# A change to a kernel

A Trainium2 kernel in raw Bass. Each change is traced through the code before it is run; then its result is given, and at the end why.

## The inputs

From the reference program:

~~~python
D_MODEL = 1024
BATCH = 1
SEQ = 128
DEPTH = 2
DEC_BATCH = 1
DEC_SEQ = 512
PAST_LEN = 128
GRID_W = 64
N_BRANCH = 4
BR_W = 512
H_A = 4
DK_A = 128
DV_A = 128
CHUNK = 64
CONV_K = 3
HY_BANDS = 16
HY_EMB = 1 + 2 * HY_BANDS
HY_FF = 64
H_C = 4
DH_C = 128
WIN_R = 8
WIN_C = 16
H_D = 4
DQK_D = 64
DV_D = 128
Q_BLOCK = 128
ROPE_BASE = 10000.0
EPS = 1e-6
N_A = 4 * BR_W + 4 * H_A
N_B = 4 * BR_W
N_C = 4 * BR_W
N_D = 4 * BR_W
N_IN = N_A + N_B + N_C + N_D
kernel_name = 'hybrid_prefix_diffusion_trunk_step'
~~~

The reference program's inputs, by name, type and shape:

~~~text
x_prompt: float32 [1, 128, 1024]
x_sample: float32 [1, 512, 1024]
state_gdn: float32 [1, 2, 2, 4, 128, 128]
cache_nat_kv: float32 [1, 2, 2, 4, 128, 128]
cache_diff_kv: float32 [1, 2, 2, 4, 128, 128]
c: float32 [1, 1024]
c_ctx: float32 [1024]
w_mod: float32 [2, 1024, 3072]
b_mod: float32 [2, 3072]
g_pre: float32 [2, 1024]
g_post: float32 [2, 1024]
w_in: float32 [2, 1024, 8208]
gdn_conv: float32 [2, 3, 1536]
gdn_a_log: float32 [2, 2, 4]
gdn_dt_bias: float32 [2, 2, 4]
gdn_norm: float32 [2, 128]
hy_conv: float32 [2, 3, 1536]
hy_w1: float32 [2, 33, 64]
hy_b1: float32 [2, 64]
hy_w2: float32 [2, 64, 64]
hy_b2: float32 [2, 64]
hy_w3: float32 [2, 64, 1024]
hy_b3: float32 [2, 1024]
hy_decay: float32 [2, 1024]
hy_skip: float32 [2, 2, 512]
nat_rpb: float32 [2, 4, 15, 31]
diff_lam: float32 [2, 4, 64]
diff_norm: float32 [2, 128]
w_branch: float32 [2, 4, 512, 1024]
w_merge: float32 [2, 1024, 4096]
b_merge: float32 [2, 4096]
w_out: float32 [2, 1024, 1024]
~~~

## The kernel

This version passes the check below. Parts that the changes do not touch are left out, as marked.

~~~python
import concourse.bass as bass
from concourse import mybir
from contextlib import ExitStack
import math
import numpy as np
DEPTH, D, NT, SAMPLE, PROMPT = 2, 1024, 640, 512, 128
TILES, KT, HEADS, W = 5, 8, 4, 128
GRID_W, WIN_R, WIN_C = 64, 8, 16
BANDS, HY_EMB, HY_FF = 16, 33, 64
EPS = 1e-6
LEVELS = 7
SP1 = NT + 1
# ... lines 13 to 18 stand in the diff
SPLIT_BLOCKS = 4 * BRANCH_BLOCKS + OUT_BLOCKS
RAW_BLOCKS = MOD_BLOCKS + SPLIT_BLOCKS
# ... lines 21 to 24 left out
def program(nc, I, O):
# ... lines 26 to 28 left out
    with ctx:
        def sb(name, shape, dt=f32):
            return ctx.enter_context(nc.sbuf_tensor(name, [shape[0], int(np.prod(shape[1:]))], dt))
        def view(t, *dims, at=0):
            n = int(np.prod(dims))
            names = "abcd"[:len(dims)]
            return t[:, at:at + n].rearrange(
                "p (" + " ".join(names) + ") -> p " + " ".join(names),
# ... lines 37 to 44 stand in the diff
        y_hi, y_lo = view(y_hi_t, HEADS, NT), view(y_lo_t, HEADS, NT)
        merged_t = sb("merged", [128, KT, NT])
        merged = view(merged_t, KT, NT)
        tmp640 = sb("tmp640", [128, NT])
        ident, ones = sb("ident", [128, 128]), sb("ones", [128, 128])
        tri_t, strict_t = sb("tri", [128, 2, 128]), sb("strict", [128, 2, 128])
        tri, strict = view(tri_t, 2, 128), view(strict_t, 2, 128)
        level_t, level_now = sb("level", [128, LEVELS, 384], u8), sb("level_now", [128, 384], u8)
        level, level_v = view(level_t, LEVELS, 384), view(level_now, 3, 128)
        swap = sb("swap", [128, 128])
        dist = sb("dist", [128, TILES])
        neg_half = sb("neg_half", [128, 16])
        small_t = sb("small", [128, DEPTH * HEADS, NSMALL])
        small = view(small_t, DEPTH * HEADS, NSMALL)
        vecs_t = sb("vecs", [128, DEPTH, NVEC])
# ... lines 60 to 69 left out
        ab_s = sb("ab_s", [128, 10, 40])
# ... lines 71 to 88 left out
        psum_a = [ctx.enter_context(nc.psum_tensor(f"proj{i}", [128, 1024], f32)) for i in range(2)]
        M = ctx.enter_context(nc.psum_tensor("mix", [128, 2048], f32))
        passed = {n: ctx.enter_context(nc.semaphore(f"passed_{n}")) for n in ("SP", "Pool", "PE", "Activation", "DVE")}
        class Signal:
            all = []
            def __init__(self, name, per_layer, first=0, step=1):
                self.sem = ctx.enter_context(nc.semaphore(name))
                self.per, self.step = per_layer, step
                self.first = max(first, 1) if step == 1 else 0
                Signal.all.append(self)
            def at(self, layer, n):
                return layer * (self.per * self.step) + n * self.step + self.first
        def held(eng):
# ... lines 102 to 114 stand in the diff
        rope_in = [Signal(f"rope_in{i}", 1, step=16) for i in range(2)]
        consts_in = Signal("consts_in", 0, step=16)
# ... lines 117 to 119 left out
        mod_row, mod_t = Signal("mod_row", MOD_BLOCKS // 4), Signal("mod_t", 1)
# ... lines 121 to 123 left out
        x_rn = Signal("x_rn", 1)
        x_n = Signal("x_n", 1)
        xt_mm = Signal("xt_mm", KT)
        ht_raw = Signal("ht_raw", KT)
        h_ready = Signal("h_ready", KT)
# ... lines 129 to 131 left out
        gc_mm = Signal("gc_mm", 1)
# ... lines 133 to 136 left out
        hid_mm = Signal("hid_mm", 2)
        hid_arg = Signal("hid_arg", 2)
        hid_sin = Signal("hid_sin", 2)
# ... lines 140 to 161 left out
                      ("s", "mx", "p", "pn", "pt_mm", "pt"))
        Dd = attention("D", ("in0", "in1", "kv0", "kv1"), ("tr", "vt", "rope", "ss", "rn", "on", "ot", "y", "stored"),
# ... lines 164 to 170 stand in the diff
        x_back = Signal("x_back", 1, step=16)
        x_reload = Signal("x_reload", 1, step=16)
# ... lines 173 to 176 left out
        feat = pre.take(NT)[0:HY_EMB]
        hy_w12 = pre.take(2 * HY_FF)[0:HY_FF]
        hid_tmp = pre.take(2, NT)[0:HY_FF]
# ... lines 180 to 182 left out
        gate_b = end.take(2, D)
        y_cm = end.take(2, NT)
        diag = end.take(16, 128)
# ... lines 186 to 200 left out
        S = a.take(2, 128)
# ... lines 202 to 218 left out
        t1, t2 = view(tmp640, 4, 128), view(gate_sg_t, 4, 128)
# ... lines 220 to 228 left out
        d_o = c_.take(TILES, 128)
        d_sq = c_.take(NT)
        cosT, sinT = c_.take(512), c_.take(512)
        rope_tmp = c_.take(512)
# ... lines 233 to 244 stand in the diff
            eng.wait_ge(started, 1)
        block = ctx.enter_context(nc.Block())
        @block.sync
        def _(sp):
            for s in Signal.all:
                if s.per and s.first:
# ... lines 251 to 257 stand in the diff
                sp.wait_ge(hi_ready.sem, hi_ready.at(layer, 0))
# ... lines 259 to 270 stand in the diff
                    held(sp)
                    sp.wait_ge(lo_ready.sem, lo_ready.at(layer, n - RING + 1))
                    held(sp)
                    load(static % RING, src)
                for b in range(4):
                    with sp.Fori(0, HEADS) as h:
                        for s in range(UNIT):
                            stream(h * UNIT + (base(b) + s), s, I["w_in"][layer, b, h * UNIT + s, :, :])
                    with sp.Fori(0, 2) as i:
                        for s in range(6):
                            stream(i * 6 + (base(b) + HEADS * UNIT + s), s, I["w_mb"][layer, b, i * 6 + s, :, :])
                with sp.Fori(0, OUT_BLOCKS // RING) as i:
                    for s in range(RING):
                        stream(i * RING + (base(4) + s), s, I["w_out"][layer, i * RING + s, :, :])
        @block.gpsimd
        def _(pool):
            P = nc.gpsimd
            start(pool)
            for dst, src in ((ident, I["ident"]), (ones, I["ones"]), (tri_t, I["tri"]), (strict_t, I["strict"]),
                             (level_in, I["level"]), (swap, I["swap"]), (dist, I["dist"]), (small_t, I["small"]),
# ... lines 291 to 297 stand in the diff
            pool.dma_start(O["x"][SAMPLE:NT, :], I["x_prompt"]).then_inc(x_out.sem, 16)
            pool.wait_ge(x_out.sem, 32)
            pool.wait_ge(consts_in.sem, N_CONST)
            pool.wait_ge(level_cast.sem, 1)
            def power(layer, start_sig, n_wait, done_sig, cols):
                pool.wait_ge(start_sig.sem, start_sig.at(layer, n_wait))
                held(pool)
                P.tensor_tensor(stat[:, 0:cols], stat[:, 0:cols], neg_half[:, 0:cols], ALU.pow).then_inc(done_sig.sem, done_sig.step)
            with pool.Fori(0, DEPTH) as layer:
                if True:
                    pool.dma_start(lam_in[:, :], I["lam"][layer, :, :].to_broadcast([128, 256])).then_inc(layer_in2[0].sem, layer_in2[0].step)
                    pool.dma_start(ab_w[:, :], I["ab_w"][layer, :, :]).then_inc(layer_in2[1].sem, layer_in2[1].step)
                    pool.dma_start(hy_w12[0:HY_FF, :], I["w12"][layer, :, :]).then_inc(layer_in2[2].sem, layer_in2[2].step)
                    pool.dma_start(feat[:, :], I["feat"]).then_inc(layer_in2[3].sem, layer_in2[3].step)
                power(layer, x_sq, 1, x_rn, 5)
                pool.wait_ge(h_ready.sem, h_ready.at(layer, KT))
                held(pool)
                pool.wait_ge(hid_sin.sem, hid_sin.at(layer, 2))
                held(pool)
                P.memset(pad, 0.0).then_inc(pad_zero.sem, pad_zero.step)
                with pool.Fori(0, HEADS) as h:
                    it = layer * HEADS + h
                    if True:
                        pool.wait_ge(A_su.sem, A_su.at(layer, h * 5))
                        held(pool)
                        pool.dma_start(S, I["state"][layer, h, :, :].rearrange("p (a b) -> p a b", a=2)).then_inc(A_s_in.sem, A_s_in.step)
# ... lines 324 to 336 left out
                    P.drain().then_inc(A_stored.sem, A_stored.step)
                pool.wait_ge(A_y.sem, A_y.at(layer, HEADS))
                held(pool)
                for i, (dst, src) in enumerate(((F_s, "F_s"), (F_p, "F_p"), (Fi_s, "Fi_s"), (Fi_p, "Fi_p"))):
                    pool.dma_start(dst, I[src].rearrange("p (a b) -> p a b", b=dst.shape[-1]) if len(dst.shape) == 3
                                                 else I[src].rearrange("p (a b c) -> p a b c", b=6, c=128)).then_inc(B_const[i].sem, B_const[i].step)
                pool.dma_start(w3[0:65], I["w3"][layer, :, :].rearrange("p (a b) -> p a b", a=4)).then_inc(layer_in2[4].sem, layer_in2[4].step)
                pool.dma_start(dec_abs, I["decay"][layer, :, :].rearrange("o (a b) -> o a b", a=4).to_broadcast([128, 4, 256])).then_inc(layer_in2[5].sem, layer_in2[5].step)
                pool.wait_ge(B_y.sem, B_y.at(layer, HEADS))
                held(pool)
                with pool.Fori(0, HEADS) as h:
                    pool.wait_ge(C["y"].sem, C["y"].at(layer, h))
                    held(pool)
                    pool.dma_start(ctx_k, I["nat_kT"][layer, h, :, :]).then_inc(C["in0"].sem, C["in0"].step)
                    pool.dma_start(ctx_v, I["nat_v"][layer, h, :, :]).then_inc(C["in1"].sem, C["in1"].step)
                    pool.dma_start(bias, I["bias"][layer, h, :, :]).then_inc(C["in2"].sem, C["in2"].step)
# ... lines 353 to 360 left out
                    P.drain().then_inc(C["stored"].sem, C["stored"].step)
                pool.wait_ge(C["y"].sem, C["y"].at(layer, HEADS))
                held(pool)
                pool.dma_start(cosT, I["cos"]).then_inc(rope_in[0].sem, rope_in[0].step)
                pool.dma_start(sinT, I["sin"]).then_inc(rope_in[1].sem, rope_in[1].step)
                with pool.Fori(0, HEADS) as h:
                    pool.wait_ge(Dd["y"].sem, Dd["y"].at(layer, h))
                    held(pool)
                    pool.dma_start(ctx_k, I["diff_kT"][layer, h, :, :]).then_inc(Dd["in0"].sem, Dd["in0"].step)
                    pool.dma_start(ctx_v, I["diff_v"][layer, h, :, :]).then_inc(Dd["in1"].sem, Dd["in1"].step)
# ... lines 371 to 378 left out
                    P.drain().then_inc(Dd["stored"].sem, Dd["stored"].step)
# ... lines 380 to 390 left out
        def _(pe):
# ... lines 392 to 394 left out
            def mm(out, l, r, start=True, stop=True):
                return T.matmul(out, l, r, start=start, stop=stop)
# ... lines 397 to 407 left out
            def project(layer, n, p, static, pstatic, parts=None):
                pe.wait_ge(hi_ready.sem, hi_ready.at(layer, n + 1))
                pe.wait_ge(lo_ready.sem, lo_ready.at(layer, n + 1))
                pe.wait_ge(proj_taken.sem, proj_taken.at(layer, p - 1))
                args = (static, h_hi_v, h_lo_v, KT, 0, psum_a[pstatic % 2])
                if parts is None:
                    product(*args).then_inc(block_done.sem, block_done.step)
                    return None
                def piece(i):
                    last = product(*args, part=range(i * KT // parts, (i + 1) * KT // parts))
                    if i == parts - 1:
                        last.then_inc(block_done.sem, block_done.step)
                return piece
            with pe.Fori(0, DEPTH) as layer:
                if True:
                    pe.wait_ge(cond_ready.sem, 1)
                    pe.wait_ge(ytm.sem, ytm.at(layer, 0))
                    held(pe)
# ... lines 426 to 435 stand in the diff
                                last = mm(M[:, bass.ds(i * 16 + (1536 + 8 * g + 2 * s), 2)], gate_sg[0:2, g, 128 * s:128 * s + 128], ident[0:2, 0:2])
                    pe.drain().then_inc(mod_t.sem, mod_t.step)
# ... lines 438 to 441 left out
                for k in range(KT):
                    at = 1024 * (k % 2)
                    if k >= 2:
                        pe.wait_ge(ht_raw.sem, ht_raw.at(layer, k - 1))
# ... lines 446 to 462 stand in the diff
                    for j, (w, x) in enumerate(((ab_w_hi, h_hi_v), (ab_w_hi, h_lo_v), (ab_w_lo, h_hi_v))):
                        a, z = k == 0 and j == 0, k == KT - 1 and j == 2
# ... lines 465 to 479 stand in the diff
                held(pe)
                with pe.Fori(0, HEADS) as h:
# ... lines 482 to 547 left out
                    piece = unit(0, h, 5, 4)
# ... lines 549 to 573 left out
                def merge(b, y_sig):
                    pe.wait_ge(y_sig.sem, y_sig.at(layer, HEADS))
                    held(pe)
                    def pair(i, q, ahead=True):
# ... lines 578 to 582 left out
                        for s in range(2):
                            pe.wait_ge(merged_step.sem, merged_step.at(layer, step + s - 1))
                            last = product(q, y_hi, y_lo, HEADS, HEADS * s, M[:, 1024 * s:1024 * s + NT])
                            last.then_inc(*((br_mm.sem, br_mm.step) if s == 0 else (block_done.sem, block_done.step)))
# ... lines 587 to 610 left out
                with pe.Fori(0, HEADS) as h:
                    pe.wait_ge(B_y.sem, B_y.at(layer, h))
                    pe.wait_ge(merged_step.sem, merged_step.at(layer, 8))
# ... lines 614 to 621 left out
                    for r in range(2):
                        if r == 0:
                            pe.wait_ge(B_conv.sem, B_conv.at(layer, h * 3 + 1))
                            src = [B_c[:, 0, x:x + 128] for x in CONV_TILE]
                        else:
                            pe.wait_ge(B_z1.sem, B_z1.at(layer, h + 1))
                            src = [z1[:, 128 * t:128 * t + 128] for t in range(TILES)]
# ... lines 629 to 641 left out
                with pe.Fori(0, HEADS) as h:
                    unit(2, h, 2)
                    pe.wait_ge(C["y"].sem, C["y"].at(layer, h))
                    pe.wait_ge(merged_step.sem, merged_step.at(layer, 16))
                    pe.wait_ge(proj_taken.sem, proj_taken.at(layer, h * UNIT + (pbase(2) + 3)))
                    for t in range(TILES):
                        tr(M[:, 1024 + 128 * t:1152 + 128 * t], vT[:, 128 * t:128 * t + 128])
                    tr(M[:, 1664:1792], kT[:, SAMPLE:NT]).then_inc(C["tr"].sem, C["tr"].step)
                    for i in range(3):
                        pe.wait_ge(C[f"in{i}"].sem, C[f"in{i}"].at(layer, h + 1))
                    def scores(m):
# ... lines 653 to 658 left out
                        else:
                            mm(M[:, 512:640], q, kT[:, SAMPLE:NT]).then_inc(C["s"].sem, C["s"].step)
# ... lines 661 to 680 left out
                with pe.Fori(0, HEADS) as h:
                    unit(3, h, 2)
                    pe.wait_ge(Dd["y"].sem, Dd["y"].at(layer, h))
                    pe.wait_ge(merged_step.sem, merged_step.at(layer, 24))
                    pe.wait_ge(proj_taken.sem, proj_taken.at(layer, h * UNIT + (pbase(3) + 3)))
# ... lines 686 to 689 left out
                    tr(M[:, 1664:1792], kT[:, SAMPLE:NT]).then_inc(Dd["tr"].sem, Dd["tr"].step)
# ... lines 691 to 693 left out
                    pe.wait_ge(proj_taken.sem, proj_taken.at(layer, h * UNIT + (pbase(3) + 4)))
# ... lines 695 to 707 left out
                    piece = unit(3, h, 4, 4)
                    for m in range(5):
# ... lines 710 to 715 left out
                        first = 0 if m < 4 else 4
                        for t in range(first, TILES):
# ... lines 718 to 720 left out
                        for t in range(first, TILES):
                            v = ctx_v if (t == 4 and m < 4) else v_t[:, t, :]
                            last = mm(M[:, NT:NT + 128], PT[:, t, 0:128], v, t == first, t == 4)
# ... lines 724 to 729 left out
                    last.then_inc(Dd["ot"].sem, Dd["ot"].step)
                merge(3, Dd["y"])
# ... lines 732 to 738 stand in the diff
                        last = tr(M[:, 1024 * (n % 2) + 128 * t:1024 * (n % 2) + 128 * t + 128],
# ... lines 740 to 750 stand in the diff
                        back(n - 1)
                back(OUT_BLOCKS - 1)
        @block.scalar
        def _(act):
# ... lines 755 to 761 stand in the diff
            def split_hi(layer, n, static):
                r, s = static % RING, static % SPLITS
                act.wait_ge(raw_in[r].sem, raw_in[r].at(layer, raw_uses(n, static)))
                act.wait_ge(block_done.sem, block_done.at(layer, n - SPLITS + 1))
                copy(w_hi[:, s, :, :], raw[:, r, :, :]).then_inc(hi_ready.sem, hi_ready.step)
            def taken(instruction):
                instruction.then_inc(proj_taken.sem, proj_taken.step)
            act.wait_ge(x_in.sem, 2 * x_in.step)
            with act.Fori(0, DEPTH) as layer:
                def rows(g):
                    act.wait_ge(mod_mm.sem, mod_mm.at(layer, 4 * g + 4))
                    copy(gate_sg[0:2, g % 2, 0:512], M[0:2, 512 * (g % 2):512 * (g % 2) + 512]).then_inc(mod_row.sem, mod_row.step)
# ... lines 774 to 778 left out
                last.then_inc(x_ss.sem, x_ss.step)
                for g in range(3, MOD_BLOCKS // 4):
# ... lines 781 to 788 stand in the diff
                    act.wait_ge(xt_mm.sem, xt_mm.at(layer, k + 1))
                    if k >= 2:
                        act.wait_ge(h_ready.sem, h_ready.at(layer, k - 1))
                    A.activation(gate_sg[:, k % 2, 0:SAMPLE], M[:, at:at + SAMPLE], ACT.Identity,
# ... lines 793 to 803 stand in the diff
                A.activation(exp_alog[:, :], vecs[:, layer, V_ALOG:V_ALOG + 8], ACT.Exp)
# ... lines 805 to 814 stand in the diff
                    copy(pad[:, 1:1 + SAMPLE], p[:, 0:SAMPLE])
                    taken(copy(pad[:, 2 + SAMPLE:2 + NT], p[:, SAMPLE:NT]))
                def unit_hi(b, h, j):
                    split_hi(layer, h * UNIT + (base(b) + j), j)
                def head_block(b, h, j):
                    if j >= 2:
                        unit_hi(b, h, j + 2)
                    act.wait_ge(block_done.sem, block_done.at(layer, h * UNIT + (base(b) + j + 1)))
                    return psum_a[j % 2]
                with act.Fori(0, HEADS) as h:
# ... lines 825 to 833 left out
                    copy(A_tmv[:, :, 4, :], M[:, 1536:1920].rearrange("p (w c) -> p w c", w=3)).then_inc(A_tm.sem, A_tm.step)
# ... lines 835 to 839 left out
                    copy(kqT, M[:, 0:1280].rearrange("p (t j c) -> p t j c", t=5, j=2)).then_inc(A_kqt.sem, A_kqt.step)
# ... lines 841 to 843 left out
                    for d, t in groups:
                        copy(Qn[:, d, t, :], dec[:, d, t, :], -1.0).then_inc(A_qn.sem, A_qn.step)
                    with act.Fori(1, LEVELS) as lv:
                        for gi, (d, t) in enumerate(groups):
                            act.wait_ge(A_q.sem, A_q.at(layer, h * (3 * (LEVELS - 1)) + lv * 3 + (gi - 2)))
                            src = M[:, 512 * gi:512 * gi + (512 if gi < 2 else 256)].rearrange("p (d t c) -> p d t c", c=128, d=1 if gi < 2 else 2)
                            copy(Qn[:, d, t, :], src, -1.0).then_inc(A_qn.sem, A_qn.step)
                    act.wait_ge(A_wt_mm.sem, A_wt_mm.at(layer, h + 1))
                    copy(Qn[:, :, 0:4, :], M[:, 0:1024].rearrange("p (d t c) -> p d t c", d=2, t=4), -1.0).then_inc(A_wt.sem, A_wt.step)
                    for n in range(5):
                        act.wait_ge(A_va.sem, A_va.at(layer, h * 5 + (n + 1)))
                        copy(vn, M[:, 1024:1280].rearrange("p (d c) -> p d c", d=2)).then_inc(A_vn.sem, A_vn.step)
                    unit_hi(0, h, 7)
                def merge(b):
                    def pair(i, q, ahead=True):
                        n = i * 6 + (base(b) + HEADS * UNIT + 3 * q)
                        step = i * 4 + (8 * b + 2 * q)
                        for s in range(2):
                            act.wait_ge(block_done.sem, block_done.at(layer, n + s + 1))
                            act.wait_ge(merged_step.sem, merged_step.at(layer, step + s - 1))
# ... lines 864 to 878 left out
                with act.Fori(0, HEADS) as h:
# ... lines 880 to 886 left out
                    copy(Hf, M[:, 0:2048].rearrange("p (f o c) -> p f o c", f=8, o=2)).then_inc(B_h.sem, B_h.step)
                    p = head_block(1, h, 3)
                    for r in range(2):
                        act.wait_ge(B_tr.sem, B_tr.at(layer, h * 2 + (r + 1)))
                        copy(vt_b, M[:, 1024:1664].rearrange("p (t c) -> p t c", t=5)).then_inc(B_vt.sem, B_vt.step)
# ... lines 892 to 897 left out
                def evacuate(b, X_, h):
# ... lines 899 to 903 left out
                    copy(k_p, M[:, 1664:1792]).then_inc(X_["vt"].sem, X_["vt"].step)
# ... lines 905 to 908 left out
                with act.Fori(0, HEADS) as h:
# ... lines 910 to 917 left out
                    for m in range(5):
# ... lines 919 to 921 left out
                        if m < 4:
                            copy(PT[:, :, 128 * m:128 * m + 128], M[:, 1024:1664].rearrange("p (t c) -> p t c", t=5)).then_inc(C["pt"].sem, C["pt"].step)
                        else:
                            copy(PTp, M[:, 1536:1664]).then_inc(C["pt"].sem, C["pt"].step)
# ... lines 926 to 929 left out
                with act.Fori(0, HEADS) as h:
# ... lines 931 to 942 left out
                    for m in range(5):
# ... lines 944 to 947 left out
                        copy(PT[:, f:TILES, 0:128], M[:, 128 * f:NT].rearrange("p (t c) -> p t c", c=128)).then_inc(Dd["pt"].sem, Dd["pt"].step)
                        if m < 4:
                            probs(m + 1)
                    unit_hi(3, h, 6)
# ... lines 952 to 958 stand in the diff
                        act.wait_ge(yt_mm.sem, yt_mm.at(layer, n - 1))
                    taken(copy(y_cm[:, n % 2, :], psum_a[n % 2][:, 0:NT]))
                    if n < OUT_BLOCKS - 2:
                        split_hi(layer, base(4) + n + 2, n + 2)
                act.wait_ge(ytm.sem, ytm.at(layer, OUT_BLOCKS))
                held(act)
                for t in range(TILES):
                    A.drain()
                    last = A.activation(psum_a[0][:, :], y_tm[:, t, :], ACT.Square, accum_out=stat[:, t:t + 1])
                last.then_inc(y_ss.sem, y_ss.step)
        @block.vector
        def _(dve):
            V = nc.vector
# ... lines 972 to 978 stand in the diff
            def mul(out, a_, b_):
                return tt(out, a_, b_, ALU.mult)
            def add(out, a_, b_):
                return tt(out, a_, b_, ALU.add)
            def fence():
                held(dve)
                dve.drain()
# ... lines 986 to 991 left out
            def split_lo(layer, n, static):
                r, s = static % RING, static % SPLITS
                dve.wait_ge(raw_in[r].sem, raw_in[r].at(layer, raw_uses(n, static)))
                dve.wait_ge(hi_ready.sem, hi_ready.at(layer, n + 1))
                tt(w_lo[:, s, :, :], raw[:, r, :, :], w_hi[:, s, :, :].bitcast(f32), ALU.subtract).then_inc(lo_ready.sem, lo_ready.step)
            def split_y(h, sig):
# ... lines 998 to 1000 left out
                tt(y_lo[:, h, :], tmp640[:, :], y_hi[:, h, :].bitcast(f32), ALU.subtract).then_inc(sig.sem, sig.step)
# ... lines 1002 to 1011 left out
            with dve.Fori(0, DEPTH) as layer:
# ... lines 1013 to 1017 left out
                V.tensor_reduce(lam_s[:, 0:2], tmp640[:, 0:128].rearrange("p (a c) -> p a c", a=2), AX.X, ALU.add).then_inc(lam_v.sem, lam_v.step)
# ... lines 1019 to 1025 left out
                tt(lam_s[:, 4:5], lam_s[:, 3:4], lam_s[:, 2:3], ALU.subtract)
                V.tensor_scalar(lam_s[:, 5:6], vec(V_LAM), -1.0, 1.0, ALU.mult, ALU.add)
                fence()
                tt(lam_s[:, 4:5], lam_s[:, 4:5], vec(V_LAM), ALU.subtract)
# ... lines 1030 to 1034 left out
                mul(gate_post, mod[:, 16:24, :].rearrange("p k g -> p g k"), over(vec(V_POST, 8).unsqueeze(1), 2, 8)).then_inc(mod_ready.sem, mod_ready.step)
                dve.wait_ge(layer_in2[1].sem, layer_in2[1].at(layer, 1))
# ... lines 1037 to 1051 stand in the diff
                    V.tensor_scalar(turns, x, 1.0 / (2 * math.pi), MAGIC, ALU.mult, ALU.add)
                    fence()
                    V.tensor_scalar(turns, turns, MAGIC, None, ALU.subtract)
                    fence()
                    V.scalar_tensor_tensor(x, turns, -6.28125, x, ALU.mult, ALU.add)
                    fence()
# ... lines 1058 to 1071 stand in the diff
                fence()
                V.scalar_tensor_tensor(ab(8), ab(6), -1.0, ab(6), ALU.mult, ALU.max).then_inc(ab_v.sem, ab_v.step)
                dve.wait_ge(ab_l.sem, ab_l.at(layer, 1))
                V.scalar_tensor_tensor(ab(6), ab(6), 0.0, ab(8), ALU.max, ALU.add)
                V.tensor_scalar(ab(9), ab(9), 1.0, None, ALU.add)
                fence()
# ... lines 1078 to 1090 stand in the diff
                    fence()
                    V.scalar_tensor_tensor(out, pad[:, 0:SP1], w(0), out, ALU.mult, ALU.add)
                    fence()
                    V.scalar_tensor_tensor(out, pad[:, 2:2 + SP1], w(2), out, ALU.mult, ALU.add).then_inc(sig.sem, sig.step)
                with dve.Fori(0, HEADS) as h:
                    def col(i, d, t=None):
                        if t is None:
                            return ab_s[:, bass.ds(h * 5 + (40 * i + 20 * d), 5)]
                        return ab_s[:, bass.ds(h * 5 + (40 * i + 20 * d + t), 1)]
                    for j in range(3):
                        if j == 2:
                            unit_lo(layer, 0, h, 4)
                        dve.wait_ge(proj_taken.sem, proj_taken.at(layer, h * UNIT + (pbase(0) + j + 1)))
# ... lines 1104 to 1141 left out
                    def update(lv, kind="inner"):
# ... lines 1143 to 1149 left out
                        first = kind == "first"
# ... lines 1151 to 1186 left out
                    dve.wait_ge(A_ot.sem, A_ot.at(layer, h + 1))
                    fence()
# ... lines 1189 to 1198 stand in the diff
                            else:
                                dve.wait_ge(block_done.sem, block_done.at(layer, n + 3))
                            dve.wait_ge(proj_taken.sem, proj_taken.at(layer, p + s + 1))
                            br, out = M[:, 1024 * s:1024 * s + NT], merged[:, i * 4 + (2 * q + s), :]
                            if b == 0:
                                last = mul(out, gate_sg[:, s, :], br)
                            else:
                                fence()
                                mul(tmp640[:, :], gate_sg[:, s, :], br)
# ... lines 1208 to 1213 stand in the diff
                            split_lo(layer, n + 5, q + 5)
                            split_lo(layer, n + 6, q + 6)
                    if b < 3:
                        with dve.Fori(0, 2) as i:
# ... lines 1218 to 1225 left out
                parts = ((slice(0, SAMPLE), slice(0, SAMPLE)), (slice(SAMPLE, NT), slice(SAMPLE + 1, SP1)))
                with dve.Fori(0, HEADS) as h:
# ... lines 1228 to 1232 left out
                    for j in range(4):
                        if j >= 2:
                            unit_lo(layer, 1, h, j + 2)
                        if j < 3:
                            dve.wait_ge(proj_taken.sem, proj_taken.at(layer, h * UNIT + (pbase(1) + j + 1)))
                            convolve(B_c[:, j, :], h, 9 + 3 * j, B_conv)
                    re, im = (M[:, x:x + 512].rearrange("p (f c) -> p f c", f=4) for x in (1024, 1536))
                    for r in range(2):
# ... lines 1241 to 1252 left out
                        if r == 0:
                            dve.wait_ge(proj_taken.sem, proj_taken.at(layer, h * UNIT + (pbase(1) + 4)))
# ... lines 1255 to 1273 left out
                with dve.Fori(0, HEADS) as h:
                    unit_lo(layer, 2, h, 4)
                    dve.wait_ge(C["in2"].sem, C["in2"].at(layer, h + 1))
                    def logits(m):
# ... lines 1278 to 1285 left out
                        V.tensor_reduce(stat[:, m:m + 1], s if m < 4 else s[:, SAMPLE:NT], AX.X, ALU.max, negate=True).then_inc(C["mx"].sem, C["mx"].step)
# ... lines 1287 to 1303 left out
                with dve.Fori(0, HEADS) as h:
# ... lines 1305 to 1317 left out
                    def maxima(m):
                        dve.wait_ge(Dd["s"].sem, Dd["s"].at(layer, h * 5 + (m + 1)))
                        first = 0 if m < 4 else SAMPLE
# ... lines 1321 to 1327 left out
                    for m in range(5):
                        dve.wait_ge(Dd["p"].sem, Dd["p"].at(layer, h * 5 + (m + 1)))
                        first = 0 if m < 4 else SAMPLE
# ... lines 1331 to 1347 left out
                    V.scalar_tensor_tensor(tmp640[:, :], M[:, 0:NT], lam_s[:, 5:6], gT, ALU.mult, ALU.mult)
                    split_y(h, Dd["y"])
                    unit_lo(layer, 3, h, 7)
# ... lines 1351 to 1361 stand in the diff
                    dve.wait_ge(yt_mm.sem, yt_mm.at(layer, n + 1))
                    V.tensor_copy(y_tm[:, :, 128 * n:128 * n + 128],
# ... lines 1364 to 1367 left out
                dve.wait_ge(gate_bc.sem, gate_bc.at(layer, 1))
                for t in range(TILES):
                    V.scalar_tensor_tensor(y_tm[:, t, :], y_tm[:, t, :], stat[:, t:t + 1], gate_b[:, int(t == 4), :], ALU.mult, ALU.mult)
# ... lines 1371 to 1467 left out
def kernel(**inputs):
# ... lines 1469 to 1473 left out
    I = {k[3:]: nc.dram_tensor(k, v.shape, mybir.dt.from_np(v.dtype), kind="ExternalInput").ap() for k, v in arrays.items()}
# ... lines 1475 to 1482 left out
~~~

## The check

Each version is built for the chip and then run in the instruction-level simulator with its race detector on. The run must end, and the outputs must be finite and agree with the reference within bounds. A version can fail by a data race, a semaphore race, a deadlock, NaN or inf, wrong values, a read of memory that it has not written, or a refusal by the build. The simulator fills memory that was never written with NaN and refuses most reads of bytes that still belong to an earlier tile.

## Change 1, to the kernel above

~~~diff
--- before.py
+++ after.py
@@ -13,6 +13,7 @@
 CONV_TILE = [0, 128, 256, 384, 513]
 BIAS_W = 14 * GRID_W
 RING, SPLITS = 2, 2
+MOD_RING = 4
 UNIT, MERGE_BLOCKS = 4, 12
 MOD_BLOCKS, BRANCH_BLOCKS, OUT_BLOCKS = 24, HEADS * UNIT + MERGE_BLOCKS, 8
 BRANCH_PROJ = HEADS * UNIT + 8
@@ -37,8 +38,8 @@
                 **{x: d for x, d in zip(names[:-1], dims[:-1])}) if len(dims) > 1 else t[:, at:at + n]
         h_hi, h_lo = (sb(n, [128, KT, NT], f32r) for n in ("h_hi", "h_lo"))
         h_hi_v, h_lo_v = view(h_hi, KT, NT), view(h_lo, KT, NT)
-        raw_t = sb("raw", [128, RING, KT, 128])
-        raw = view(raw_t, RING, KT, 128)
+        raw_t = sb("raw", [128, MOD_RING, KT, 128])
+        raw = view(raw_t, MOD_RING, KT, 128)
         w_hi_t, w_lo_t = (sb(n, [128, SPLITS, KT, 128], f32r) for n in ("w_hi", "w_lo"))
         w_hi, w_lo = view(w_hi_t, SPLITS, KT, 128), view(w_lo_t, SPLITS, KT, 128)
         y_hi_t, y_lo_t = (sb(n, [128, HEADS, NT], f32r) for n in ("y_hi", "y_lo"))
@@ -102,13 +103,13 @@
             eng.sem_inc(passed[eng.engine.name], 1)
         def per_unit(name, k=1, step=1, first=0):
             return Signal(name, HEADS * k, step=step, first=first)
-        raw_in = [Signal(f"raw_in{s}", RAW_BLOCKS // RING, step=16) for s in range(RING)]
+        raw_in = [Signal(f"raw_in{s}", MOD_BLOCKS // MOD_RING + (SPLIT_BLOCKS // RING if s < RING else 0), step=16)
+                  for s in range(MOD_RING)]
         hi_ready = Signal("weight_hi_ready", SPLIT_BLOCKS, first=RING)
         lo_ready = Signal("weight_lo_ready", SPLIT_BLOCKS, first=RING)
         block_done = Signal("block_done", SPLIT_BLOCKS, first=SPLITS)
         proj_taken = Signal("proj_taken", 4 * BRANCH_PROJ + OUT_BLOCKS, first=2)
-        mod_mm = Signal("mod_mm", MOD_BLOCKS, first=RING)
-        raw_zero = Signal("raw_zero", 0)
+        mod_mm = Signal("mod_mm", MOD_BLOCKS, first=MOD_RING)
         pad_zero = Signal("pad_zero", 1)
         level_cast = Signal("level_cast", 0)
         x_ss, y_ss = Signal("x_ss", 1), Signal("y_ss", 1)
@@ -164,7 +165,7 @@
                        ("s", "p", "pn", "pt_mm", "pt", "pv", "o"))
         Dd["mx"] = per_unit("D_mx", 10)
         br_mm, merged_step = Signal("branch_mm", 16), Signal("merged_step", 32, first=2)
-        m_split = Signal("merged_split", 1)
+        m_split = Signal("merged_split", KT)
         yt_mm, ytm = Signal("y_t", OUT_BLOCKS), Signal("y_tm", OUT_BLOCKS)
         gate_diag, gate_mm, gate_bc = Signal("gate_diag", 1), Signal("gate_mm", 1), Signal("gate_bc", 1)
         y_sq, y_rn, x_new = Signal("y_sq", 1), Signal("y_rn", 1), Signal("x_new", 1)
@@ -233,12 +234,13 @@
         def raw_uses(n, static):
             if isinstance(n, int):
                 return (MOD_BLOCKS + n) // RING + 1
-            return n // RING + (MOD_BLOCKS // RING + 1)
+            return n // RING + (MOD_BLOCKS // MOD_RING + 1)
         def base(b):
             return b * BRANCH_BLOCKS
         def pbase(b):
             return b * BRANCH_PROJ
         D_scores = (psum_a[1][:, 0:NT], M[:, 1024:1024 + NT])
+        AB_AT, GC_AT = 1664, 1792
         N_CONST = 10 * 16
         started = ctx.enter_context(nc.semaphore("started"))
         def start(eng):
@@ -251,7 +253,6 @@
                     sp.sem_inc(s.sem, s.first)
             sp.drain().then_inc(started, 1)
             start(sp)
-            sp.wait_ge(raw_zero.sem, 1)
             with sp.Fori(0, DEPTH) as layer:
                 def load(slot, src):
                     sp.dma_start(raw[:, slot, :, :], src.rearrange("p (k c) -> p k c", k=KT)).then_inc(raw_in[slot].sem, raw_in[slot].step)
@@ -259,12 +260,12 @@
                 held(sp)
                 sp.wait_ge(lo_ready.sem, lo_ready.at(layer, 0))
                 held(sp)
-                with sp.Fori(0, MOD_BLOCKS // RING) as i:
-                    for s in range(RING):
-                        sp.wait_ge(mod_mm.sem, mod_mm.at(layer, i * RING + (s - 1)))
+                with sp.Fori(0, MOD_BLOCKS // MOD_RING) as i:
+                    for s in range(MOD_RING):
+                        sp.wait_ge(mod_mm.sem, mod_mm.at(layer, i * MOD_RING + (s + 1 - MOD_RING)))
                         held(sp)
-                        load(s, I["w_mod"][layer, i * RING + s, :, :])
-                sp.wait_ge(mod_mm.sem, mod_mm.at(layer, MOD_BLOCKS))
+                        load(s, I["w_mod"][layer, i * MOD_RING + s, :, :])
+                sp.wait_ge(mod_mm.sem, mod_mm.at(layer, MOD_BLOCKS - RING))
                 held(sp)
                 def stream(n, static, src):
                     sp.wait_ge(hi_ready.sem, hi_ready.at(layer, n - RING + 1))
@@ -291,7 +292,6 @@
                              (vecs_t, I["vecs"]), (cond_raw, I["cond"])):
                 pool.dma_start(dst[:, :], src).then_inc(consts_in.sem, 16)
             P.memset(neg_half[:, :], -0.5)
-            P.memset(raw_t[:, :], 0.0).then_inc(raw_zero.sem, raw_zero.step)
             pool.dma_start(x_tm[:, 0:4, :], I["x_sample"].rearrange("(t p) d -> p t d", p=128)).then_inc(x_in.sem, x_in.step)
             pool.dma_start(x_tm[:, 4, :], I["x_prompt"]).then_inc(x_in.sem, x_in.step)
             pool.dma_start(O["x"][0:SAMPLE, :], I["x_sample"]).then_inc(x_out.sem, 16)
@@ -426,10 +426,10 @@
                     with pe.Fori(0, MOD_BLOCKS // 8) as i:
                         for g in range(2):
                             for s in range(4):
-                                pe.wait_ge(raw_in[s % RING].sem, raw_in[s % RING].at(layer, i * 4 + (2 * g + s // RING + 1)))
+                                pe.wait_ge(raw_in[s].sem, raw_in[s].at(layer, i * 2 + (g + 1)))
                                 for k in range(KT):
                                     last = mm(M[0:2, 512 * g + 128 * s:512 * g + 128 * s + 128], cond[:, 2 * k:2 * k + 2],
-                                              raw[:, s % RING, k, :], k == 0, k == KT - 1)
+                                              raw[:, s, k, :], k == 0, k == KT - 1)
                                 last.then_inc(mod_mm.sem, mod_mm.step)
                             pe.wait_ge(mod_row.sem, mod_row.at(layer, i * 2 + (g + 1)))
                             for s in range(4):
@@ -446,17 +446,14 @@
                     for t in range(TILES):
                         last = tr(M[:, at + 128 * t:at + 128 * (t + 1)], x_n_v[:, t, 128 * k:128 * (k + 1)])
                     last.then_inc(xt_mm.sem, xt_mm.step)
+                def hidden(j):
+                    src = feat[0:HY_EMB, :] if j == 0 else hid_tmp[0:HY_FF, 0, :]
+                    w = hy_w12[0:HY_EMB, 0:HY_FF] if j == 0 else hy_w12[0:HY_FF, HY_FF:2 * HY_FF]
+                    mm(M[0:HY_FF, 0:SAMPLE], w, src[:, 0:SAMPLE])
+                    mm(M[0:HY_FF, SAMPLE:NT], w, src[:, SAMPLE:NT]).then_inc(hid_mm.sem, hid_mm.step)
                 pe.wait_ge(h_ready.sem, h_ready.at(layer, KT))
                 held(pe)
-                for j in range(2):
-                    src = feat[0:HY_EMB, :] if j == 0 else hid_tmp[0:HY_FF, 0, :]
-                    w = hy_w12[0:HY_EMB, 0:HY_FF] if j == 0 else hy_w12[0:HY_FF, HY_FF:2 * HY_FF]
-                    if j:
-                        pe.wait_ge(hid_sin.sem, hid_sin.at(layer, 1))
-                        held(pe)
-                    mm(M[0:HY_FF, 0:SAMPLE], w, src[:, 0:SAMPLE])
-                    mm(M[0:HY_FF, SAMPLE:NT], w, src[:, SAMPLE:NT]).then_inc(hid_mm.sem, hid_mm.step)
-                    project(layer, j, j, j, j)
+                hidden(0)
                 pe.wait_ge(ab_split.sem, ab_split.at(layer, 1))
                 for k in range(KT):
                     cols = slice(16 * k, 16 * k + 16)
@@ -465,15 +462,24 @@
                         mm(M[0:16, 1024:1024 + SAMPLE], w[:, cols], x[:, k, 0:SAMPLE], a, z)
                         last = mm(M[0:16, 1024 + SAMPLE:1024 + NT], w[:, cols], x[:, k, SAMPLE:NT], a, z)
                 last.then_inc(ab_mm.sem, ab_mm.step)
+                piece = project(layer, 0, 0, 0, 0, 4)
+                piece(0)
                 pe.wait_ge(ab_row.sem, ab_row.at(layer, 1))
                 for t in range(TILES):
-                    last = mm(M[:, 16 * t:16 * t + 16], tmp640[0:16, 128 * t:128 * t + 128], ident[0:16, 0:16])
+                    last = mm(M[:, AB_AT + 16 * t:AB_AT + 16 * t + 16], tmp640[0:16, 128 * t:128 * t + 128], ident[0:16, 0:16])
                 last.then_inc(ab_t.sem, ab_t.step)
+                piece(1)
+                piece(2)
+                pe.wait_ge(hid_sin.sem, hid_sin.at(layer, 1))
+                held(pe)
+                hidden(1)
+                piece(3)
                 pe.wait_ge(ab_v.sem, ab_v.at(layer, 2))
                 g = ab_s[:, 0:40]
                 for d in range(2):
-                    mm(M[:, 512 + 20 * d:512 + 20 * d + 20], tri[:, d, :], ab_s[:, 20 * d:20 * d + 20])
-                mm(M[:, 576:616], ones[:, :], g).then_inc(gc_mm.sem, gc_mm.step)
+                    mm(M[:, GC_AT + 20 * d:GC_AT + 20 * d + 20], tri[:, d, :], ab_s[:, 20 * d:20 * d + 20])
+                mm(M[:, GC_AT + 64:GC_AT + 104], ones[:, :], g).then_inc(gc_mm.sem, gc_mm.step)
+                project(layer, 1, 1, 1, 1)
                 def unit(b, h, j, parts=None):
                     return project(layer, h * UNIT + (base(b) + j), h * UNIT + (pbase(b) + j), j, j, parts)
                 pe.wait_ge(ab_done.sem, ab_done.at(layer, 1))
@@ -732,7 +738,7 @@
                 def back(n):
                     pe.wait_ge(proj_taken.sem, proj_taken.at(layer, pbase(4) + n + 1))
                     if n == 0:
-                        pe.wait_ge(gate_bc.sem, gate_bc.at(layer, 1))
+                        pe.wait_ge(merged_step.sem, merged_step.at(layer, 32))
                     if n >= 2:
                         pe.wait_ge(ytm.sem, ytm.at(layer, n - 1))
                     for t in range(TILES):
@@ -740,11 +746,12 @@
                                   y_cm[:, n % 2, 128 * t:128 * t + 128])
                     last.then_inc(yt_mm.sem, yt_mm.step)
                 pe.wait_ge(gate_diag.sem, gate_diag.at(layer, 1))
-                pe.wait_ge(merged_step.sem, merged_step.at(layer, 32))
+                pe.wait_ge(proj_taken.sem, proj_taken.at(layer, pbase(4)))
                 for n in range(4):
-                    last = mm(M[:, 512 * n:512 * n + 512], ones[:, :], diag[:, 4 * n:4 * n + 4, :])
+                    last = mm(psum_a[n // 2][:, 512 * (n % 2):512 * (n % 2) + 512], ones[:, :], diag[:, 4 * n:4 * n + 4, :])
                 last.then_inc(gate_mm.sem, gate_mm.step)
-                pe.wait_ge(m_split.sem, m_split.at(layer, 1))
+                pe.wait_ge(m_split.sem, m_split.at(layer, KT))
+                pe.wait_ge(gate_bc.sem, gate_bc.at(layer, 1))
                 for n in range(OUT_BLOCKS):
                     project(layer, base(4) + n, pbase(4) + n, n, n)
                     if n:
@@ -755,7 +762,6 @@
             A = nc.scalar
             start(act)
             act.wait_ge(consts_in.sem, N_CONST)
-            act.wait_ge(raw_zero.sem, 1)
             A.activation(cond[:, :], cond_raw[:, :], ACT.Silu).then_inc(cond_ready.sem, cond_ready.step)
             def copy(out, x, scale=1.0):
                 return A.activation(out, x, ACT.Copy, scale=scale)
@@ -781,8 +787,6 @@
                     rows(g)
                 act.wait_ge(lam_v.sem, lam_v.at(layer, 1))
                 A.activation(lam_s[:, 2:4], lam_s[:, 0:2], ACT.Exp).then_inc(lam_e.sem, lam_e.step)
-                split_hi(layer, 0, 0)
-                split_hi(layer, 1, 1)
                 act.wait_ge(mod_ready.sem, mod_ready.at(layer, 1))
                 for k in range(KT):
                     at = 1024 * (k % 2)
@@ -793,11 +797,13 @@
                                  scale=g_scale[:, k, 0:1], bias=mod[:, k, 0:1])
                     A.activation(gate_sg[:, k % 2, SAMPLE:NT], M[:, at + SAMPLE:at + NT], ACT.Identity,
                                            scale=g_scale[:, k, 1:2], bias=mod[:, k, 1:2]).then_inc(ht_raw.sem, ht_raw.step)
-                for j in range(2):
+                    if k in (2, 4):
+                        split_hi(layer, k // 2 - 1, k // 2 - 1)
+                def sine(j):
                     act.wait_ge(hid_arg.sem, hid_arg.at(layer, j + 1))
                     out = hid_tmp[0:HY_FF, 0, :] if j == 0 else hid_t[0:HY_FF, :]
                     A.activation(out, hid_tmp[0:HY_FF, 0, :], ACT.Sin).then_inc(hid_sin.sem, hid_sin.step)
-                    split_hi(layer, 2 + j, 2 + j)
+                sine(0)
                 ab = lambda i: ab_s[:, 40 * i:40 * i + 40]
                 act.wait_ge(ab_v.sem, ab_v.at(layer, 1))
                 A.activation(ab(9), ab(7), ACT.Exp, scale=-1.0)
@@ -805,10 +811,13 @@
                 A.activation(ab(8), ab(8), ACT.Exp, scale=-1.0)
                 A.drain()
                 A.activation(ab(8), ab(8), ACT.Ln, bias=1.0).then_inc(ab_l.sem, ab_l.step)
+                sine(1)
                 act.wait_ge(ab_v.sem, ab_v.at(layer, 3))
                 A.activation(ab(2), ab(8), ACT.Exp)
                 A.activation(ab(3), ab(3), ACT.Exp)
                 A.activation(ab(4), ab(7), ACT.Exp).then_inc(gc_e.sem, gc_e.step)
+                split_hi(layer, 2, 2)
+                split_hi(layer, 3, 3)
                 act.wait_ge(pad_zero.sem, pad_zero.at(layer, 1))
                 def to_pad(conv, h, j, p):
                     act.wait_ge(conv.sem, conv.at(layer, h * 3 + j))
@@ -952,7 +961,8 @@
                     unit_hi(3, h, 7)
                 merge(3)
                 act.wait_ge(gate_mm.sem, gate_mm.at(layer, 1))
-                copy(gate_b, M[:, 0:2048].rearrange("p (g c) -> p g c", g=2)).then_inc(gate_bc.sem, gate_bc.step)
+                copy(gate_b[:, 0, :], psum_a[0][:, :])
+                copy(gate_b[:, 1, :], psum_a[1][:, :]).then_inc(gate_bc.sem, gate_bc.step)
                 for n in range(OUT_BLOCKS):
                     act.wait_ge(block_done.sem, block_done.at(layer, base(4) + n + 1))
                     if n >= 2:
@@ -972,7 +982,6 @@
             V.memset(hid_t[64:65, :], 1.0)
             start(dve)
             dve.wait_ge(consts_in.sem, N_CONST)
-            dve.wait_ge(raw_zero.sem, 1)
             V.tensor_copy(level_t[:, :], level_in).then_inc(level_cast.sem, level_cast.step)
             def tt(out, a_, b_, op):
                 return V.tensor_tensor(out, a_, b_, op)
@@ -1037,15 +1046,15 @@
                 V.tensor_copy(ab_w_hi[:, :], ab_w[:, :])
                 fence()
                 tt(ab_w_lo[:, :], ab_w[:, :], ab_w_hi[:, :].bitcast(f32), ALU.subtract).then_inc(ab_split.sem, ab_split.step)
-                split_lo(layer, 0, 0)
-                split_lo(layer, 1, 1)
                 for k in range(KT):
                     dve.wait_ge(ht_raw.sem, ht_raw.at(layer, k + 1))
                     V.tensor_copy(h_hi_v[:, k, :], gate_sg[:, k % 2, :])
                     fence()
                     tt(h_lo_v[:, k, :], gate_sg[:, k % 2, :], h_hi_v[:, k, :].bitcast(f32), ALU.subtract).then_inc(h_ready.sem, h_ready.step)
+                    if k in (3, 5):
+                        split_lo(layer, k // 2 - 1, k // 2 - 1)
                 x, turns = hid_tmp[0:HY_FF, 0, :], tmp640[0:HY_FF, :]
-                for j in range(2):
+                def argument(j):
                     dve.wait_ge(hid_mm.sem, hid_mm.at(layer, j + 1))
                     V.tensor_scalar(x, M[0:HY_FF, 0:NT], vecs[0:HY_FF, layer, V_HB1 + j:V_HB1 + j + 1], None, ALU.add)
                     fence()
@@ -1058,14 +1067,14 @@
                     V.scalar_tensor_tensor(x, turns, -(2 * math.pi - 6.28125), x, ALU.mult, ALU.add)
                     fence()
                     V.tensor_scalar(x, x, 3.1415925, -3.1415925, ALU.min, ALU.max).then_inc(hid_arg.sem, hid_arg.step)
-                    split_lo(layer, 2 + j, 2 + j)
+                argument(0)
                 ab = lambda i: ab_s[:, 40 * i:40 * i + 40]
                 dht = lambda v: v.rearrange("p (d h t) -> p d h t", d=2, h=4)
                 dve.wait_ge(ab_mm.sem, ab_mm.at(layer, 1))
                 fence()
                 V.tensor_copy(tmp640[0:16, :], M[0:16, 1024:1024 + NT]).then_inc(ab_row.sem, ab_row.step)
                 dve.wait_ge(ab_t.sem, ab_t.at(layer, 1))
-                src = M[:, 0:80].rearrange("p (t d k h) -> p k d h t", t=5, d=2, k=2)
+                src = M[:, AB_AT:AB_AT + 80].rearrange("p (t d k h) -> p k d h t", t=5, d=2, k=2)
                 for d in range(2):
                     add(dht(ab(6))[:, d], src[:, 0, d], over(vecs[:, layer, V_DT + 4 * d:V_DT + 4 * d + 4].unsqueeze(2), 4, 5))
                     V.tensor_copy(dht(ab(7))[:, d], src[:, 1, d])
@@ -1078,13 +1087,16 @@
                 V.reciprocal(ab(1), ab(9))
                 V.scalar_tensor_tensor(ab(0).rearrange("p (a t) -> p a t", t=5), ab(6).rearrange("p (a t) -> p a t", t=5), -1.0,
                                                over(exp_alog[:, :].unsqueeze(2), 8, 5), ALU.mult, ALU.mult).then_inc(ab_v.sem, ab_v.step)
+                argument(1)
                 dve.wait_ge(gc_mm.sem, gc_mm.at(layer, 1))
-                V.tensor_copy(ab(8), M[:, 512:552])
-                V.tensor_copy(ab(7), M[:, 576:616])
+                V.tensor_copy(ab(8), M[:, GC_AT:GC_AT + 40])
+                V.tensor_copy(ab(7), M[:, GC_AT + 64:GC_AT + 104])
                 fence()
                 tt(ab(3), ab(7), ab(8), ALU.subtract).then_inc(ab_v.sem, ab_v.step)
                 dve.wait_ge(gc_e.sem, gc_e.at(layer, 1))
                 mul(ab(5), ab(1), ab(2)).then_inc(ab_done.sem, ab_done.step)
+                split_lo(layer, 2, 2)
+                split_lo(layer, 3, 3)
                 def convolve(out, h, first, sig):
                     w = lambda i: small[:, layer * HEADS + h, first + i:first + i + 1]
                     V.tensor_scalar(out, pad[:, 1:1 + SP1], w(1), None, ALU.mult)
@@ -1189,10 +1201,19 @@
                     V.scalar_tensor_tensor(tmp640[:, :], M[:, 0:NT], vec(V_GDN), A_zb, ALU.mult, ALU.mult)
                     split_y(h, A_y)
                     unit_lo(layer, 0, h, 7)
+                def split_merged(k):
+                    fence()
+                    V.tensor_copy(h_hi_v[:, k, :], merged[:, k, :])
+                    fence()
+                    tt(h_lo_v[:, k, :], merged[:, k, :], h_hi_v[:, k, :].bitcast(f32), ALU.subtract).then_inc(m_split.sem, m_split.step)
                 def merge(b):
                     def pair(i, q, ahead=True):
                         n = i * 6 + (base(b) + HEADS * UNIT + 3 * q)
                         p = i * 4 + (pbase(b) + HEADS * UNIT + 2 * q)
+                        if not ahead:
+                            dve.wait_ge(block_done.sem, block_done.at(layer, n + 2))
+                            for k in range(KT - 2):
+                                split_merged(k)
                         for s in range(2):
                             if s == 0:
                                 dve.wait_ge(br_mm.sem, br_mm.at(layer, i * 2 + (4 * b + q + 1)))
@@ -1208,6 +1229,8 @@
                                 fence()
                                 last = add(out, out, tmp640[:, :])
                             last.then_inc(merged_step.sem, merged_step.step)
+                            if not ahead:
+                                split_merged(KT - 2 + s)
                             if s == 0:
                                 split_lo(layer, n + 4, q + 4)
                         if ahead:
@@ -1351,11 +1374,6 @@
                 mul(diag, over(ident[:, :].unsqueeze(1), 16, 128),
                     over(gate_post_t[:, :].unsqueeze(2), 16, 128)).then_inc(gate_diag.sem, gate_diag.step)
                 merge(3)
-                dve.wait_ge(block_done.sem, block_done.at(layer, base(4)))
-                fence()
-                V.tensor_copy(h_hi[:, :], merged_t[:, :])
-                fence()
-                tt(h_lo[:, :], merged_t[:, :], h_hi[:, :].bitcast(f32), ALU.subtract).then_inc(m_split.sem, m_split.step)
                 for n in range(OUT_BLOCKS):
                     if n < OUT_BLOCKS - 2:
                         split_lo(layer, base(4) + n + 2, n + 2)
~~~

### Trace

1. Hunks in order.
- `MOD_RING = 4` is added.
- `raw_t` grows from 2 to 4 slots, plus 2·8·128·4 = 8192 bytes per partition.
- `raw_in` becomes four signals with a new per-layer count. `mod_mm` gets `first=MOD_RING`. `raw_zero` goes.
- `m_split` counts KT per layer.
- `raw_uses`: one of its two returns is edited. `AB_AT, GC_AT = 1664, 1792` are added (PSUM bank 3 of `M`).
- SP: the wait on `raw_zero` goes; the modulation loads use four slots; the wait before streaming is `MOD_BLOCKS - RING`.
- Pool: the memset of `raw_t` goes.
- PE: modulation reads `raw[:, s]`; `hidden` and `project` pieces are interleaved; ab transposes and gc products move to bank 3; the gate broadcast moves to `psum_a`; `back(0)` waits on `merged_step`.
- ACT and DVE: `split_hi`/`split_lo` for blocks 0 to 3 move; `sine` and `argument` become functions; the gate copies read `psum_a`; the merged split goes row by row inside the last pair.

2. Signal arithmetic. For step 1, `at(layer, n)` is `layer * per + n + first`, with `first` pre-added by SP, so it is met after n increments in that layer. For step 16, `first` is 0 and the value is 16·(layer·per + n). `MOD_BLOCKS` is 24, `BRANCH_BLOCKS` 4·4 + 12 = 28, `SPLIT_BLOCKS` 4·28 + 8 = 120. `raw_in[0]` and `raw_in[1]` count 6 + 60 = 66 per layer; `raw_in[2]` and `raw_in[3]` count 6.

3. Do the modulation loads and reads agree? SP at i=0, s=0 waits for `mod_mm.at(0, -3)` = 1, and 4 is preset, so it passes. Block 4 (i=1, s=0) waits `at(0, 1)`, block 0 consumed. Block 23 (i=5, s=3) waits for 20, block 19 consumed in slot 3. PE for block 8i + 4g + s waits `raw_in[s].at(layer, i * 2 + (g + 1))`: the first is 16, block 12 (i=1, g=1, s=0) is 64, and the last is 6·16 = 96. One load per slot is in flight, so 16 increments of one DMA cannot be mixed with another's. Correct.

4. Is the shortened wait before streaming enough? `mod_mm.at(layer, MOD_BLOCKS - RING)` means 22 blocks done. Slot 0 last held block 20 and slot 1 block 21, both read. Stream blocks use `static % RING`, slots 0 and 1 only. The reuse is ordered.

5. Who writes `raw` before its first read, with the memset gone? Each load fills all KT·128 columns of its slot, and PE waits for it. The three removed waits on `raw_zero` go with the removed increment, so none is orphaned in the printed lines.

6. Do the split waits use the right load count? Slot 0 now receives 6 modulation loads per layer, so split block n in slot n % 2 is load number n//2 + 7. The edited return gives `n // RING + (MOD_BLOCKS // MOD_RING + 1)` = n//2 + 7. The other return is untouched: `if isinstance(n, int): return (MOD_BLOCKS + n) // RING + 1`. For n = 0 that is 24//2 + 1 = 13; for n = 1, 25//2 + 1 = 13.

7. Is the integer branch reached? ACT calls `split_hi(layer, k // 2 - 1, k // 2 - 1)` at k = 2 with a Python k, so n is the int 0. It then runs `act.wait_ge(raw_in[r].sem, raw_in[r].at(layer, raw_uses(n, static)))`, in layer 0 a wait for 13·16 = 208 on `raw_in[0]`. DVE's `split_lo(layer, 0, 0)` at k = 3 waits for 208 likewise.

8. Can `raw_in[0]` reach 208? After modulation it stands at 96. SP's `stream` for n = 0 waits `hi_ready.at(0, -1)` = 1, preset 2, and loads: 112. For n = 1, `hi_ready.at(0, 0)` = 2 passes, and `lo_ready.at(0, 0)` passes: slot 1 reaches 112. For n = 2 SP waits `hi_ready.at(0, 1)` = 3, which needs the first `split_hi` to finish. That split waits for 208, which needs seven stream loads in slot 0, blocks 0, 2, ... 12. No other printed load increments `raw_in`. SP waits for ACT, and ACT waits for SP.

9. Could another engine free it? ACT stops after its third `ht_raw`. DVE gives `h_ready` for k = 0, 1, 2; its loop body for k = 3 needs the fourth `ht_raw`, which never comes. PE runs on in the `xt_mm` loop until it waits for later `ht_raw`, or at the latest at `h_ready.at(layer, KT)`. None of them increments `hi_ready` or `raw_in`. The circle holds on every schedule, in layer 0.

10. Remaining places, first the reshuffled prologue. `hidden(0)` writes banks 0 and 1; ab products write columns 1024 to 1663. The ab transposes at 1664 to 1743 come after `ab_row`, when DVE has read bank 3. The gc products at 1792 to 1895 come after `ab_v` 2, behind DVE's reads of `AB_AT`. `hidden(1)` overwrites banks 0 and 1 after `hid_sin` 1, which follows `argument(0)`. The second `argument` writes `tmp640` after `ab_t`, when PE has read it. Nothing here collides.

11. `project(layer, 0, 0, 0, 0, 4)` has parts = 4 and returns `piece`; pieces 0 to 3 are all called. `project(layer, 1, 1, 1, 1)` leaves parts None and runs at once.

12. Last pair of `merge(3)`: n = 84 + 16 + 6 + 3 = 109, and `block_done.at(layer, n + 2)` means blocks through 110 done, the last gate block reading `h_hi`. Rows 0 to 5 of `merged` are complete by then; rows 6 and 7 are split after their own `last`. Eight `m_split` increments match `at(layer, KT)`.

13. Gate: PE writes both `psum_a` after `proj_taken.at(layer, pbase(4))`, and ACT copies before `gate_bc`, for which PE waits before the first output projection. `back(0)` into `M` waits on all 32 `merged_step`. These are ordered.

14. Space: the SBUF total cannot be formed, since many allocations are left out; the growth is 8 KiB against the 208 KiB or so per partition that the Trainium skill's SBUF page gives as usable. A refusal cannot be shown.

15. Weighing. The certain fault is the unedited integer return of `raw_uses`, which asks for load 13 of slot 0 when only 7 can arrive before the first split. It comes before any of the reshuffled code executes to an end, and no race was found ahead of it. The forecast is a hang in layer 0, with ACT on `raw_in[0]` and SP on `hi_ready`.

Verdict before the run: it deadlocks (chance of passing: 3 in 100).

### Result

The version failed with a data race.

~~~text
RaceCondition: Single-core race (core 0)
READ(neg_half) without proper synchronization with prior op WRITE(neg_half) which is Pool instruction #15, but this READ is only synchronized with Pool instructions through #4.
Prior Instruction I-1211 :  PL Memset out=[dt.float32@neg_half_set:[[16, 128], [1, 16]]] mode=Const constant=3204448256 
Current Instruction I-1244 :  PL TensorTensor out=[dt.float32@stat_set:[[64, 128], [1, 5]]] in=[dt.float32@stat_set:[[64, 128], [1, 5]], dt.float32@neg_half_set:[[16, 128], [1, 5]]] op=AluOpType.pow  update:S[x_rn]++1
~~~

## Trying a fix

The prior op, Pool #15 (I-1211), is `P.memset(neg_half[:, :], -0.5)`. The read, I-1244, is the ALU.pow in `power(layer, x_sq, 1, x_rn, 5)`, ordered only behind Pool #4. Before the change the next Pool instruction, the memset of `raw_t`, incremented `raw_zero`; ACT waited for it before `x_sq` could follow, and so ordered the read. Deleting that memset and its waits removed the only printed completion behind `neg_half`; step 5 missed this second use. The repair puts a completion on the memset itself and adds a wait for it. Pool, the only printed reader, waits once before its loop, so every `power` call is covered. Steps 6 to 8 also stand: the integer return of `raw_uses` asks for load 13 where 7 is right, so the integer branch goes and every call takes the new count.

~~~diff
--- before.py
+++ after.py
@@ -113,4 +113,5 @@
         pad_zero = Signal("pad_zero", 1)
         level_cast = Signal("level_cast", 0)
+        neg_set = Signal("neg_set", 0)
         x_ss, y_ss = Signal("x_ss", 1), Signal("y_ss", 1)
         rope_in = [Signal(f"rope_in{i}", 1, step=16) for i in range(2)]
@@ -233,6 +234,4 @@
         rope_tmp = c_.take(512)
         def raw_uses(n, static):
-            if isinstance(n, int):
-                return (MOD_BLOCKS + n) // RING + 1
             return n // RING + (MOD_BLOCKS // MOD_RING + 1)
         def base(b):
@@ -292,5 +291,5 @@
                              (vecs_t, I["vecs"]), (cond_raw, I["cond"])):
                 pool.dma_start(dst[:, :], src).then_inc(consts_in.sem, 16)
-            P.memset(neg_half[:, :], -0.5)
+            P.memset(neg_half[:, :], -0.5).then_inc(neg_set.sem, neg_set.step)
             pool.dma_start(x_tm[:, 0:4, :], I["x_sample"].rearrange("(t p) d -> p t d", p=128)).then_inc(x_in.sem, x_in.step)
             pool.dma_start(x_tm[:, 4, :], I["x_prompt"]).then_inc(x_in.sem, x_in.step)
@@ -300,4 +299,5 @@
             pool.wait_ge(consts_in.sem, N_CONST)
             pool.wait_ge(level_cast.sem, 1)
+            pool.wait_ge(neg_set.sem, 1)
             def power(layer, start_sig, n_wait, done_sig, cols):
                 pool.wait_ge(start_sig.sem, start_sig.at(layer, n_wait))
~~~

`neg_set` starts at 0, gets one increment when the memset completes, and Pool waits for 1 before any `power`, so the read is ordered and no later increment can race. Block 0 now waits for 7 loads, 112, which slot 0 reaches before the first split; blocks 112 to 119 keep the right count as well. One semaphore is added. The remaining risk is a fault in the moved prologue or the merged split, which the first stop hid. Chance of passing: 82 in 100.

The patched version passed the check.

The run confirms that the two repairs together pass; it was not run on a chip. `neg_set` cures the missing order, keeps the whole change and costs one semaphore and one Pool wait. The `raw_uses` hunk had no run of its own. Two corrections: that ACT's wait led to `x_sq` is a guess at left-out lines. The later blocks get the right count from the patch, they do not all "keep" it: the printed calls pass blocks 114 to 119 as Python ints, and for block 114 the failing version asked for load 70, where 64 is right.

## Why change 1 failed

What protected these lines is printed in full: DVE waited on `raw_zero` before the copy that increments `level_cast`, and Pool waits on `level_cast`, so Pool learned through DVE that its own memset was over. The rule is the message's: a Pool read needs a synchronised completion of the Pool write; issue order does not count.

On a chip likely only the checker objects: both instructions cover 128 partitions, so each Q7 core reads what it wrote itself, whereas the Trainium skill's GPSIMD page warns of partitions that a different core wrote. Not run.

The trace in hindsight. Step 5 went wrong by what it left out. It closed with "The three removed waits on `raw_zero` go with the removed increment, so none is orphaned in the printed lines". That is true, and rules out a wait that nothing meets, but not a lost order. The step asked who fills `raw`, and did not ask what else the signal ordered. The diff shows the neighbour: the context line `P.memset(neg_half[:, :], -0.5)` has no `then_inc`, and `power` reads `neg_half` on the same engine.

Step 15's "no race was found ahead of it" falls with that. The read precedes `x_rn`, and the first moved split comes later, at k = 2 of the ACT loop, so the race is met first.

Steps 6 to 9 recount correctly: the wait for 208 cannot be met where `raw_in[0]` stops at 112. That second fault follows from the printed lines, but no run reached it: the failing version stopped at the race, and the patched version removes the integer branch.

To carry over. When a change deletes an instruction that carries an increment, list the earlier unsignalled writes on that engine and follow every wait on that semaphore, including a path back to the same engine, to see which later reads it ordered.
